# A change to a kernel

A Trainium2 kernel in Tile. Each change is traced through the code before it is run; then its result is given, and at the end why.

## The inputs

From the reference program:

~~~python
D_MODEL = 1024
BATCH = 1
SEQ = 512
DEPTH = 1
D_CONV = D_MODEL // 2
CONV_W = 3
D_RWKV = D_MODEL // 2
HEAD_SIZE = 64
N_HEADS = D_RWKV // HEAD_SIZE
DECAY_LORA = 64
ICLR_LORA = 64
GATE_LORA = 128
GN_EPS = 64e-5
D_FF = 2816
RMS_EPS = 1e-6
COLS_A = 3 * D_CONV
COLS_B = 3 * D_RWKV + DECAY_LORA + ICLR_LORA + GATE_LORA
COLS_G = 2 * D_MODEL
COLS_IN = COLS_A + COLS_B + COLS_G
SPLIT_B = [D_RWKV, 2 * D_RWKV, 3 * D_RWKV, 3 * D_RWKV + DECAY_LORA, 3 * D_RWKV + DECAY_LORA + ICLR_LORA]
_first_inputs = first_inputs
_narrow_inputs = first_inputs
DEPTH_2 = 2
GRID_W = 64
MIX_WIDTH = 2 * D_MODEL
FOURIER_WIDTH = MIX_WIDTH // 2
N_FOURIER_GROUPS = 4
FOURIER_GROUP = FOURIER_WIDTH // N_FOURIER_GROUPS
ATTN_WIDTH = MIX_WIDTH - FOURIER_WIDTH
HEAD_DIM = 128
N_Q_HEADS = ATTN_WIDTH // HEAD_DIM
N_KV_HEADS = 2
Q_PER_KV = N_Q_HEADS // N_KV_HEADS
KV_WIDTH = N_KV_HEADS * HEAD_DIM
Q_BLOCK = 128
ROPE_THETA = 10000.0
ROPE_AXIS_DIM = HEAD_DIM // 2
N_RNN_BLOCKS = 16
def setup_inputs(seed=0):
    out = dict(first_inputs(seed))
    for name, value in second_inputs(seed + 1).items():
        if name != "x":
            out[name + "_2"] = value
    return out
def setup_inputs(seed=0):
    import zlib
    import numpy as np
    out = dict(_drawn_inputs(seed))
    spreads = {}
    factors = {'even_norm_2': 8.0,
     'even_w_in_2': 5.885,
     'fourier_w_2': 5.977,
     'q_gain_2': 8.0,
     'k_gain_2': 8.0,
     'even_w_out_2': 5.898,
     'odd_norm_2': 64.0,
     'odd_w_in_2': 26.776,
     'conv_w_2': 27.6,
     'conv_b_2': 64.0,
     'gate_a_w_2': 64.0,
     'gate_a_b_2': 64.0,
     'gate_x_w_2': 60.144,
     'gate_x_b_2': 64.0,
     'rglru_lambda_2': 64.0,
     'odd_w_out_2': 26.592,
     'final_norm_2': 8.091}
    for name, (base, spread) in spreads.items():
        noise = np.random.default_rng([zlib.crc32(name.encode()), seed]).standard_normal(out[name].shape)
        drawn = base * np.exp(spread * noise) if base else spread * noise
        out[name] = __import__('jax').numpy.asarray(drawn.astype(out[name].dtype))
    for name, factor in factors.items():
        out[name] = (out[name] * factor).astype(out[name].dtype)
    return out
~~~

## The kernel

This version passes the check below. Parts that the changes do not touch are left out, as marked.

~~~python
import heapq
import numpy as np
import concourse.bass as bass
import concourse.tile as tile
from concourse import mybir
F32 = mybir.dt.float32
F32R = mybir.dt.float32r
AF = mybir.ActivationFunctionType
ALU = mybir.AluOpType
AX = mybir.AxisListType
# ... lines 11 to 21 stand in the diff
    ("ffn1_norm", 8), ("mix_norm", 8), ("ffn2_norm", 8), ("final_norm", 8),
    ("even_norm_2", 8), ("odd_norm_2", 8), ("final_norm_2", 8),
    ("mu_b", 14), ("conv_w", 12), ("w0", 4), ("a0", 4), ("k_k", 4), ("k_a", 4),
    ("r_k", 4), ("ln_x_w", 4), ("ln_x_b", 4),
    ("conv_w_2", 64), ("conv_b_2", 16), ("gate_a_b_2", 32), ("gate_x_b_2", 32),
# ... lines 27 to 33 left out
def _vec_cols(a):
    return np.ascontiguousarray(a).reshape(-1, 128).T
def _groups(w, kt, nc):
    k, n = w.shape
    return np.ascontiguousarray(
# ... lines 39 to 50 stand in the diff
    c = np.zeros((128, _NC), np.float64)
    p = np.arange(128)[:, None]
    q = np.arange(128)[None, :]
    same = (p // 64) == (q // 64)
    m = {
# ... lines 56 to 69 stand in the diff
    c[:, _COFF["reset"]:_COFF["reset"] + 512] = (np.arange(512) % 64 != 0)[None, :]
    return c.astype(np.float32)
def _rope_block():
    t = np.arange(512)
    row = (t // 64).astype(np.float32)
    col = (t % 64).astype(np.float32)
    inv = (np.float32(10000.0) ** (-np.arange(0, 64, 2, dtype=np.float32) / np.float32(64))).astype(np.float32)
    ar = (row[:, None] * inv[None]).astype(np.float32).astype(np.float64)
    ac = (col[:, None] * inv[None]).astype(np.float32).astype(np.float64)
    c = np.concatenate([np.cos(ar), np.cos(ar), np.cos(ac), np.cos(ac)], 1)
    s = np.concatenate([-np.sin(ar), np.sin(ar), -np.sin(ac), np.sin(ac)], 1)
    o = np.stack([c, s]).reshape(2, 4, 128, 128).transpose(2, 0, 1, 3)
    return np.ascontiguousarray(o).astype(np.float32)
def _dft1_block():
    c = np.arange(256)
    j = np.arange(256)
    ang = 2 * np.pi * ((c[:, None] * np.where(j < 129, j, j - 128)[None]) % 256) / 256
    t = np.where((j < 129)[None], np.cos(ang), np.sin(ang))
    return np.ascontiguousarray(t.reshape(2, 128, 256).transpose(1, 0, 2)).astype(np.float32)
def _dft2_block():
    s = np.arange(256)
    j = np.arange(256)
    sc = 1.0 / np.sqrt(512.0 * 256.0)
    out = np.zeros((2, 2, 256, 256))
# ... lines 94 to 97 left out
    out = out.reshape(2, 2, 2, 128, 256).transpose(3, 0, 1, 2, 4)
    return np.ascontiguousarray(out).astype(np.float32)
def layout(i):
    f = lambda n: np.asarray(i[n], dtype=np.float32)
    o = {}
    o["xT"] = np.ascontiguousarray(f("x")[0].T).reshape(8, 128, 512).transpose(1, 0, 2).copy()
    o["vec"] = np.ascontiguousarray(np.concatenate([_vec_cols(f(n)) for n, _ in _VECS], 1))
    o["cst"] = _const_block()
    for n in ("ffn1", "ffn2"):
        o[n + "_g"] = _groups(f(n + "_w_gate")[0], 8, 128)
        o[n + "_u"] = _groups(f(n + "_w_up")[0], 8, 128)
        wd = f(n + "_w_down")[0]
        o[n + "_d0"] = _down_groups(wd, 0, 8)
# ... lines 111 to 118 stand in the diff
    ei = f("even_w_in_2")[0]
    o["e_f"] = _groups(np.ascontiguousarray(ei[:, 0:2048]), 8, 128)
    o["e_qkv"] = _groups(np.ascontiguousarray(ei[:, 2048:3584]), 8, 256).reshape(6, 128, 2, 4, 256)
    o["e_ag"] = _groups(np.ascontiguousarray(ei[:, 3584:4608]), 8, 128)
    fw = f("fourier_w_2")[0]
    lowr = fw[:, 0:128]
    high = fw[:, [128] + list(range(255, 128, -1))]
    o["fw"] = np.ascontiguousarray(np.stack([lowr, high], 0).transpose(2, 0, 1, 3))
    qk = np.stack([f("q_gain_2")[0], f("k_gain_2")[0]], 0)
    o["qkg"] = np.ascontiguousarray(np.broadcast_to(qk[None], (128, 2, 128)))
# ... lines 129 to 135 left out
    gw = np.stack([f("gate_a_w_2")[0], f("gate_x_w_2")[0]], 0)
    gw = gw.reshape(4, 8, 2, 128, 128).transpose(1, 3, 2, 0, 4)
    o["gw"] = np.ascontiguousarray(gw)
# ... lines 139 to 142 left out
class Op:
    __slots__ = ("seq", "eng", "fn", "args", "kw", "cost", "lat", "prio", "deps", "succ", "nd",
                 "ready", "start", "end", "table", "ins", "touch", "__dict__")
def _mask(ap):
# ... lines 147 to 152 left out
    off = int(ap.offset)
# ... lines 154 to 157 left out
    for st, cnt in dims[1:]:
        if cnt == 1 or st == 0:
            continue
        if abs(st) == 1 and g > 1:
            lo = min(0, st * (cnt - 1))
            new = set()
            for q in pos:
                a = q + lo
# ... lines 166 to 168 left out
        else:
            pos = {q + st * i for q in pos for i in range(cnt)}
# ... lines 171 to 176 left out
class Rec:
# ... lines 178 to 187 left out
        self.near, self.wait = 400, 3000.0
# ... lines 189 to 191 left out
    def tile(self, ap, tag, slots, whole=False):
        self.tag[ap.tensor.name] = (tag, whole)
        self.size[tag] = slots
        return ap
    def add(self, eng, fn, args, kw, alts=()):
# ... lines 197 to 207 left out
        deps = {}
        touch = []
        for aps, wr in ((ins, False), (outs, True)):
            for ap in aps:
                nm, p0, p1, m = _mask(ap)
                if nm in self.tag and self.tag[nm][1]:
                    p0, p1, m = 0, 128, -1
# ... lines 215 to 223 left out
        o.deps = list(deps.values())
# ... lines 225 to 238 left out
    def copy(self, out, in_, engs=("scalar", "vector")):
        f = {"scalar": "copy", "vector": "tensor_copy"}
        a = [(e, f[e], (out, in_), {}) for e in engs]
        return self.add(*a[0], alts=a[1:])
    def tt(self, out, a, b, op, engs=("vector", "gpsimd")):
        l = [(e, "tensor_tensor", (out, a, b, op), {}) for e in engs]
        return self.add(*l[0], alts=l[1:])
    def schedule(self, hold=2000.0):
# ... lines 247 to 262 left out
        use = {t: np.zeros(n + 1, np.int32) for t in self.size}
        for nm, u in uses.items():
# ... lines 265 to 276 left out
        at = {e: 0.0 for e in engs}
# ... lines 278 to 289 left out
        mode, clock, win, loads = None, 0.5, 0, {}
# ... lines 291 to 316 left out
        while len(order) < n or ends:
            freed = False
            while ends and ends[0][0] <= now:
                _, _, o = heapq.heappop(ends)
# ... lines 321 to 326 left out
            while soon and soon[0][0] <= now:
                _, _, e, o = heapq.heappop(soon)
# ... lines 329 to 470 left out
        after = mybir.DependencyInfo(mybir.DependencyClass.NoSync, mybir.DependencyReason.DATA)
# ... lines 472 to 488 left out
    for st, cnt in reversed(list(ap.ap)[1:]):
# ... lines 490 to 500 left out
def _cost(o, outs, ins):
# ... lines 502 to 504 left out
    if o.eng == "tensor":
        if o.fn == "matmul":
            m = _elems(ins[0])
            k = int(ins[0].shape[0])
            up = lambda i: 32 if i <= 32 else 64 if i <= 64 else 128
# ... lines 510 to 543 left out
class Net:
    def __init__(self, tc, a, ctx, wbufs=(3, 4, 4), slots=76):
        self.tc, self.a = tc, a
        self.nc = self.rec = Rec(tc.nc)
        self.cp = ctx.enter_context(tc.tile_pool(name="cst", bufs=1))
        self.wp = ctx.enter_context(tc.tile_pool(name="wgt", bufs=1))
        self.wbufs = dict(zip(("raw", "wh", "wl"), wbufs))
        self.tp = ctx.enter_context(tc.tile_pool(name="act", bufs=1))
        self.sp = ctx.enter_context(tc.tile_pool(name="small", bufs=4))
        self.pm = ctx.enter_context(tc.tile_pool(name="pmm", bufs=8, space=PSUM))
        self.dp = ctx.enter_context(tc.tile_pool(name="dram", bufs=1, space=bass.MemoryType.DRAM))
# ... lines 555 to 559 left out
        self.cst = self.cp.tile([128, _NC], F32, name="cst")
# ... lines 561 to 563 left out
        nc.sync.dma_start(out=self.cst, in_=a["cst"])
        self.ident = self.c("ident")
        self.cr = {}
        for m in ("ones", "bones"):
            self.cr[m] = self.cp.tile([128, 128], F32R, name="r" + m)
            nc.vector.tensor_copy(self.cr[m], self.c(m))
        self.eps6 = self.cst[:, _COFF["eps"]:_COFF["eps"] + 1]
        self.epsg = self.cst[:, _COFF["eps"] + 1:_COFF["eps"] + 2]
        self.one = self.cst[:, _COFF["eps"] + 3:_COFF["eps"] + 4]
    def c(self, n, w=128):
        return self.cst[:, _COFF[n]:_COFF[n] + w]
# ... lines 575 to 577 left out
    def nm(self, p):
        self.n += 1
        return f"{p}{self.n}"
    def T(self, dt=F32, shape=(128, 512), p="t"):
        return self.rec.tile(self.tp.tile(list(shape), dt, tag="t", name=self.nm(p), bufs=self.slots),
                             "t", self.slots)
    def sm(self, n, tag=None, bufs=None):
        tag, bufs = tag or f"s{n}", bufs or 8
        return self.rec.tile(self.sp.tile([128, n], F32, tag=tag, name=self.nm("s"), bufs=bufs), tag, bufs)
    def P(self, shape=(128, 512)):
        return self.rec.tile(self.pm.tile(list(shape), F32, tag="m", name=self.nm("pm")), "m", 8, True)
    def W(self, shape=(128, 512)):
        return self.rec.tile(self.pm.tile(list(shape), F32, tag="m", name=self.nm("pw")), "m", 8, True)
    def wt(self, shape, dt, tag):
        n = self.wbufs[tag]
        return self.rec.tile(self.wp.tile(list(shape), dt, tag=tag, name=self.nm(tag), bufs=n), tag, n)
    def run(self):
# ... lines 595 to 602 stand in the diff
            o = self.nc.sync.dma_start(out=self.x[k], in_=ap[:, k])
            if after is not None:
                o.deps.append(after)
    def store_x(self):
        t = self.dp.tile([128, 8, 512], F32, name=self.nm("xd"))
# ... lines 608 to 610 left out
    def wload(self, ap, shape):
        nc = self.nc
        raw = self.wt(shape, F32, "raw")
        nc.sync.dma_start(out=raw, in_=ap)
        h = self.wt(shape, F32R, "wh")
        l = self.wt(shape, F32R, "wl")
        nc.copy(h, raw)
        nc.vector.tensor_tensor(l, raw, h.bitcast(F32), ALU.subtract)
        return h, l
    def group(self, name, g):
# ... lines 621 to 623 left out
        return self.wload(ap[g], ap.shape[1:])
    def wload_low(self, ap, low, shape):
        nc = self.nc
        raw = self.wt(shape, F32, "raw")
        nc.sync.dma_start(out=raw, in_=ap)
# ... lines 629 to 631 left out
        nc.copy(h, raw)
        return h, l
    def put_low(self, n):
        for name, g in self.later[:n]:
            ap = self.a[name]
            self.rec.bias = self.behind
            _, l = self.wload(ap[g], ap.shape[1:])
            t = self.dp.tile(list(ap.shape[1:]), F32, name=self.nm("low"))
            self.nc.sync.dma_start(out=t, in_=l.bitcast(F32))
            self.rec.bias = 0
            self.low[name, g] = t
        self.later = self.later[n:]
    def group_tm(self, g):
        return [self.wload(self.a["e_qkv"][g][:, i], (128, 4, 256)) for i in range(2)]
    def mm3(self, out, wh, wl, xh, xl, start, stop):
        nc = self.nc
        nc.tensor.matmul(out, wh, xh, start=start, stop=False)
        nc.tensor.matmul(out, wh, xl, start=False, stop=False)
        nc.tensor.matmul(out, wl, xh, start=False, stop=stop)
    def gemm(self, out, w, xs, m=0, start=True, stop=True):
        h, l = w
        n = len(xs)
        for k, (xh, xl) in enumerate(xs):
            self.mm3(out, h[:, k, m * 128:(m + 1) * 128], l[:, k, m * 128:(m + 1) * 128], xh, xl,
                     start and k == 0, stop and k == n - 1)
    def split(self, src, dt_shape=(128, 512)):
        h = self.T(F32R, dt_shape, "h")
        l = self.T(F32R, dt_shape, "l")
        self.nc.copy(h, src)
        self.nc.vector.tensor_tensor(l, src, h.bitcast(F32), ALU.subtract)
        return h, l
# ... lines 663 to 701 left out
        self.rec.bias = self.late
# ... lines 703 to 705 left out
        self.rec.bias = 0
        return xs, rstd
    def ffn(self, n):
# ... lines 709 to 711 left out
        for ch, nk in enumerate((8, 8, 6)):
            hs = []
            for gi in range(g0, g0 + nk):
                wg = self.group(n + "_g", gi)
                pg = self.P()
                self.gemm(pg, wg, xs)
# ... lines 718 to 721 left out
                nc.vector.tensor_tensor(t, pg, rstd, ALU.mult)
# ... lines 723 to 726 left out
                hs.append(self.split(u))
# ... lines 728 to 730 left out
            for m in range(8):
                wd = self.group(f"{n}_d{ch}", m)
# ... lines 733 to 736 left out
                if ch < 2:
# ... lines 738 to 755 left out
    def _mixer(self):
        nc = self.nc
        V, G, A, PE = nc.vector, nc.gpsimd, nc.scalar, nc.tensor
# ... lines 759 to 764 left out
        lo = {}
        for t in (24, 25):
            lo[t] = self._shifted(t, self._w_in(t))
        tw = lo[24]
        A.activation(tw[0:64], tw[0:64], AF.Tanh)
        self.tw = self.split(tw)
# ... lines 771 to 784 stand in the diff
            c = self.T()
            V.tensor_tensor(c, self._w_in(4 + j), self.rstd, ALU.mult)
            u = self.T()
            V.tensor_tensor(u, self._w_in(8 + j), self.rstd, ALU.mult)
            nc.tt(c, c, u, ALU.mult)
# ... lines 790 to 795 left out
            nc.tt(o, o, b, ALU.mult)
            ya.append(self.split(o))
# ... lines 798 to 823 left out
        self.pair_out(*p.pop(0))
# ... lines 825 to 827 left out
        self.pair_out(*p.pop(1))
        p[3] = pair(3)
        out_a(2)
        self.pair_out(*p.pop(2))
        out_a(3)
        gates(1, 5)
        self.pair_out(*p.pop(3))
        gates(5, 8)
        ms = []
        for h in range(4):
            w = self.group("w_out_b", h)
            for m in range(2):
# ... lines 840 to 843 left out
                G.tensor_tensor(gb[i], gb[i], ga[i], ALU.add)
                ms.append(self.split(gb[i]))
        self.load_x(xd, self.rec.ops[-1])
# ... lines 847 to 849 left out
            self.gemm(ps, w, ms)
            V.tensor_tensor(self.x[g], self.x[g], ps, ALU.add)
    def pair(self, j, rF, kF, vF):
        nc = self.nc
# ... lines 854 to 871 stand in the diff
        V.tensor_tensor_scan(cs, self.cst[:, _COFF["reset"]:_COFF["reset"] + 512], sw, 0.0, op0=ALU.mult, op1=ALU.add)
        csm = self.T()
        V.tensor_tensor(ch(csm), ch(cs), ch(cs)[:, :, 31:32].to_broadcast([128, 8, 64]), ALU.subtract)
        F = self.sm(8)
        V.tensor_copy(F[:, 7:8], csm[:, 511:512])
        V.tensor_tensor(F[:, 0:7].unsqueeze(2), ch(csm)[:, 0:7, 63:64], ch(cs)[:, 1:8, 31:32], ALU.add)
        G.tensor_tensor(sw, csm, sw, ALU.subtract)
        A.activation(sw, sw, AF.Exp, scale=KAPPA)
        eR = self.T()
        A.activation(eR, csm, AF.Exp, scale=KAPPA)
        A.activation(csm, csm, AF.Exp, scale=-KAPPA)
        eB = csm
        A.activation(F, F, AF.Exp, scale=KAPPA)
        q = self.T()
        A.activation(q, kF, AF.Square, scale=v("k_k", j))
        ss = self.P()
        self.fold(ss, "bones", q)
# ... lines 889 to 893 left out
        AR = [self.T(shape=(128, 2, 2, 128), p="ar") for _ in range(2)]
        BK = [self.T(shape=(128, 2, 2, 128), p="bk") for _ in range(2)]
        tv = lambda t, h: t[:, 256 * h:256 * h + 256].rearrange("p (a i) -> p a i", a=2)
        for h in range(2):
            V.scalar_tensor_tensor(AR[h][:, :, 0], tv(rn, h), -1.0, tv(sw, h), op0=ALU.mult, op1=ALU.mult)
            G.tensor_tensor(AR[h][:, :, 1], tv(rF, h), tv(eR, h), ALU.mult)
        V.tensor_tensor(rn, rn, ic, ALU.mult)
        for h in range(2):
            V.tensor_tensor(BK[h][:, :, 0], tv(rn, h), tv(eB, h), ALU.mult)
        V.tensor_scalar(ic, ic, v("k_a", j), self.oka[:, j:j + 1], op0=ALU.mult, op1=ALU.add)
        G.tensor_tensor(kF, kF, ic, ALU.mult)
        for h in range(2):
            G.tensor_tensor(BK[h][:, :, 1], tv(kF, h), tv(eB, h), ALU.mult)
        V.scalar_tensor_tensor(rF, rF, v("r_k", j), kF, op0=ALU.mult, op1=ALU.mult)
        pb = self.P()
# ... lines 909 to 918 stand in the diff
        ch = lambda t: t.rearrange("p (c i) -> p c i", c=8)
        BH = [self.T(p="bh"), self.T(p="kh")]
        for i in range(2):
            for h in range(2):
                G.tensor_tensor(BH[i][:, 256 * h:256 * h + 256].rearrange("p (a c i) -> p a c i", a=2, c=2),
                                BK[h][:, :, i].rearrange("p a (c i) -> p a c i", c=2),
                                F[:, 4 * h:4 * h + 4].rearrange("p (a c) -> p a c", a=2).unsqueeze(3)
                                .to_broadcast([128, 2, 2, 64]), ALU.mult)
        dF = self.T(p="dF")
        G.tensor_tensor(ch(dF), self.c("i64", 64).unsqueeze(1).to_broadcast([128, 8, 64]),
                        F.unsqueeze(2).to_broadcast([128, 8, 64]), ALU.mult)
        pv = self.W((128, 4, 128))
        for t in range(4):
# ... lines 932 to 981 stand in the diff
        V.tensor_reduce(v8, y2, axis=AX.X, op=ALU.add)
        V.tensor_scalar(v8, v8, 1.0 / 64, 64e-5, op0=ALU.mult, op1=ALU.add)
        r8 = self.sm(8)
        A.activation(r8, v8, AF.Sqrt)
# ... lines 986 to 991 left out
        V.tensor_tensor(yc, yc, r8.unsqueeze(2).to_broadcast([128, 8, 64]), ALU.mult)
        pt = self.W((128, 4, 128))
        yt = yc.rearrange("p (a h) i -> p a (h i)", h=2)
        for t in range(4):
            PE.transpose(pt[:, t], yt[:, t], self.ident)
        o = self.T(p="yo")
        V.tensor_scalar(o, pt.rearrange("p a i -> p (a i)"), v("ln_x_w", j), v("ln_x_b", j), op0=ALU.mult, op1=ALU.add)
        G.tensor_tensor(o, o, bon, ALU.add)
        G.tensor_tensor(o, o, gF, ALU.mult)
# ... lines 1001 to 1126 stand in the diff
        nc = self.nc
        V, G, A, PE = nc.vector, nc.gpsimd, nc.scalar, nc.tensor
        x = self.x
        g12 = self.sp.tile([128, 8], F32, tag="g12", name="g12", bufs=1)
        o1, o2 = _VOFF["final_norm"], _VOFF["even_norm_2"]
# ... lines 1132 to 1143 left out
        pt = self.W((128, 4, 128))
        for t in range(4):
            PE.transpose(pt[:, t], rstd[:, t * 128:(t + 1) * 128], self.ident)
# ... lines 1147 to 1152 left out
        d1h, d1l = self.split(d1, (128, 2, 256))
        d2h, d2l = [], []
        for tr in range(2):
            d2r = self.wt((128, 2, 2, 256), F32, "raw")
            nc.sync.dma_start(out=d2r, in_=self.a["dft2"][:, tr])
            hl = [self.split(d2r[:, e], (128, 2, 256)) for e in range(2)]
            d2h.append([h for h, _ in hl])
            d2l.append([l for _, l in hl])
        fw = []
        for gp in range(2):
            fwr = self.wt((128, 2, 2, 256), F32, "raw")
            nc.sync.dma_start(out=fwr, in_=self.a["fw"][:, :, 2 * gp:2 * gp + 2])
            gs = slice(0, 2)
            p = self.T(shape=(128, 2, 256))
            m = self.T(shape=(128, 2, 256))
            G.tensor_tensor(p, fwr[:, 0, gs], fwr[:, 1, gs], ALU.add)
            G.tensor_tensor(m, fwr[:, 1, gs], fwr[:, 0, gs], ALU.subtract)
# ... lines 1170 to 1173 left out
        for g in range(4):
            fs = []
            for m in range(2):
# ... lines 1177 to 1181 left out
                fs.append(self.split(f))
            pp = []
            for tp in range(2):
                ps = self.P((128, 2, 256))
                for tt in range(2):
                    sl = slice((2 * tp + tt) * 128, (2 * tp + tt) * 128 + 128)
# ... lines 1188 to 1207 left out
            pq = seq(c2, 1)
# ... lines 1209 to 1216 left out
            for m in range(2):
                wg = self.group("e_f", 8 + 2 * g + m)
                pg = self.P()
                self.gemm(pg, wg, xs)
                sg = self.T()
# ... lines 1222 to 1297 left out
        for tp in range(2):
# ... lines 1299 to 1301 left out
        vT = []
        for tp in range(2):
# ... lines 1304 to 1310 left out
        at = []
        for g in range(4):
            qt, cq = rot(g, qtab)
            V.tensor_scalar(cq, cq, 128.0 ** -0.5, None, op0=ALU.mult)
            for hh in range(2):
# ... lines 1316 to 1318 left out
                pa = self.P()
# ... lines 1320 to 1325 left out
                for tp in range(2):
                    pts = [self.W((128, 2, 2, 128)) for _ in range(2)]
                    for tt in range(2):
                        t = 2 * tp + tt
                        sl = slice(t * 128, t * 128 + 128)
# ... lines 1331 to 1334 left out
                        cc = cq[:, 2 * t + hh:2 * t + hh + 1]
# ... lines 1336 to 1353 left out
    def gemm_tm(self, out, w, xs, t):
        sl = slice(t * 128, t * 128 + 128)
# ... lines 1356 to 1359 left out
    def odd(self):
        nc = self.nc
        V, G, A, PE = nc.vector, nc.gpsimd, nc.scalar, nc.tensor
# ... lines 1363 to 1367 left out
        ng, ab, z, z2, sr, c8, n8, n16 = [t32(n) for n in ("ng", "ab", "z", "z2", "sr", "c8", "n8", "n16")]
        V.tensor_scalar(ng, lam, -1.0, None, op0=ALU.mult)
        V.tensor_tensor(ab, lam, ng, ALU.max)
        A.activation(ab, ab, AF.Exp, scale=-1.0)
        V.tensor_scalar(z, ab, 2.0, None, op0=ALU.add)
# ... lines 1373 to 1380 left out
        V.tensor_scalar(sr, sr, 16.0, None, op0=ALU.mult)
        V.tensor_scalar(ng, ng, 0.0, 8.0, op0=ALU.max, op1=ALU.mult)
# ... lines 1383 to 1455 left out
        def out(ys):
# ... lines 1457 to 1460 left out
            for hf in range(2):
                sl = slice(256 * hf, 256 * hf + 256)
# ... lines 1463 to 1485 left out
    def last_norm(self, hf):
        nc = self.nc
        V, G, A, PE = nc.vector, nc.gpsimd, nc.scalar, nc.tensor
# ... lines 1489 to 1500 left out
        on = self.c("ones")
# ... lines 1502 to 1563 left out
~~~

## The check

Each version is built for the chip and then run in the instruction-level simulator with its race detector on. The run must end, and the outputs must be finite and agree with the reference within bounds. A version can fail by a data race, a semaphore race, a deadlock, NaN or inf, wrong values, a read of memory that it has not written, or a refusal by the build. The simulator fills memory that was never written with NaN and refuses most reads of bytes that still belong to an earlier tile. Tile gives a tile its slot at its first write; tiles of one tag take their slots in the order in which the code first writes them, while other ready work may be reordered; a deadlock over slots is found when the kernel is built.

## Change 1, to the kernel above

~~~diff
--- before.py
+++ after.py
@@ -11,11 +11,11 @@
 PSUM = bass.MemoryType.PSUM
 S = 512
 D = 1024
-_PI = 128 * 128 + 128
-def _mats(t, tp):
-    return bass.AP(tensor=t.tensor, offset=t.offset + 4 * tp * _PI, ap=[[128, 128], [_PI, 4], [1, 128]])
+_CH = 64 * 64 + 64
+def _mats(t, c):
+    return bass.AP(tensor=t.tensor, offset=t.offset + c * _CH, ap=[[64, 64], [2 * _CH, 8], [1, 64]])
 def _diag(t, r0, nr):
-    return bass.AP(tensor=t.tensor, offset=t.offset + r0 * 128, ap=[[32 * 128 + 32, 32], [128, nr], [1, 32]])
+    return bass.AP(tensor=t.tensor, offset=t.offset + r0 * 64, ap=[[16 * 64 + 16, 64], [64, nr], [1, 16]])
 KT = 8
 KAPPA = -0.6065306597126334
 _VECS = [
@@ -39,12 +39,14 @@
         w.reshape(kt, 128, n // nc, nc).transpose(2, 1, 0, 3))
 def _down_groups(w, k0, nk, nc=128):
     return _groups(np.ascontiguousarray(w[k0 * 128:(k0 + nk) * 128]), nk, nc)
-_CST = ["ident", "ones", "bones", "mS", "mST"]
+_CST = ["ident", "ones", "bones"]
 _COFF = {n: i * 128 for i, n in enumerate(_CST)}
 _COFF["i64"] = len(_CST) * 128
 _COFF["mI"] = _COFF["i64"] + 64
-_COFF["e32"] = _COFF["mI"] + 64
-_COFF["eps"] = _COFF["e32"] + 256
+_COFF["mST"] = _COFF["mI"] + 64
+_COFF["m16"] = _COFF["mST"] + 64
+_COFF["e16"] = _COFF["m16"] + 64
+_COFF["eps"] = _COFF["e16"] + 128
 _COFF["reset"] = _COFF["eps"] + 4
 _NC = _COFF["reset"] + 512
 def _const_block():
@@ -56,14 +58,15 @@
         "ident": p == q,
         "ones": np.ones((128, 128)),
         "bones": same,
-        "mS": same & (p < q),
-        "mST": same & (q < p),
     }
     for n in _CST:
         c[:, _COFF[n]:_COFF[n] + 128] = m[n]
     c[:, _COFF["i64"]:_COFF["i64"] + 64] = (p % 64) == np.arange(64)[None, :]
     c[:, _COFF["mI"]:_COFF["mI"] + 64] = (p % 64) <= np.arange(64)[None, :]
-    c[:, _COFF["e32"]:_COFF["e32"] + 256] = np.repeat(np.eye(32).reshape(4, 256), 32, 0)
+    w = np.arange(64)[None, :]
+    c[:, _COFF["mST"]:_COFF["mST"] + 64] = w < p % 64
+    c[:, _COFF["m16"]:_COFF["m16"] + 64] = (w // 32 == p % 64 // 32) & (w % 32 < 16) & (p % 32 >= 16)
+    c[:, _COFF["e16"]:_COFF["e16"] + 128] = np.repeat(np.eye(16).reshape(2, 128), 64, 0)
     c[:, _COFF["eps"]] = 1e-6
     c[:, _COFF["eps"] + 1] = 64e-5
     c[:, _COFF["eps"] + 3] = 1.0
@@ -111,8 +114,9 @@
         o[n + "_d1"] = _down_groups(wd, 8, 8)
         o[n + "_d2"] = _down_groups(wd, 16, 6)
     o["w_in"] = _groups(f("w_in")[0], 8, 128)
-    lo = np.stack([np.concatenate([f("w_decay_up")[0], f("w_iclr_up")[0]], 0), f("w_gate_up")[0]], 1)
-    o["lora"] = np.ascontiguousarray(lo)
+    z = np.zeros((64, 512), np.float32)
+    lo = [np.concatenate([f("w_decay_up")[0], z], 0), np.concatenate([z, f("w_iclr_up")[0]], 0), f("w_gate_up")[0]]
+    o["lora"] = np.ascontiguousarray(np.stack(lo, 0))
     o["w_out_a"] = _groups(f("w_out_a")[0], 4, 256)
     o["w_out_b"] = _groups(f("w_out_b")[0], 4, 256)
     o["w_o"] = _groups(f("w_o")[0], 8, 128)
@@ -595,8 +599,7 @@
         self.rec.schedule()
         self.rec.emit(self.tc)
     def D(self, p):
-        t = self.rec.tile(self.dp.tile([8, _PI], F32, name=self.nm(p)), "dram", 99, True)
-        return t
+        return self.rec.tile(self.dp.tile([16, _CH], F32, name=self.nm(p)), "dram", 99, True)
     def load_x(self, ap, after=None):
         self.x = [self.T(p="x") for _ in range(KT)]
         for k in range(KT):
@@ -771,14 +774,18 @@
         sg = self.T()
         A.activation(sg, lo[25], AF.Sigmoid)
         self.sg = self.split(sg)
-        self.lw = self.wload(self.a["lora"], (128, 2, 512))
-        zero = self.T(shape=(128, 4, 128), p="z")
+        self.lw = []
+        for i in range(3):
+            raw = self.T()
+            nc.sync.dma_start(out=raw, in_=self.a["lora"][i])
+            self.lw.append(self.split(raw))
+        zero = self.T(shape=(128, 8, 64), p="z")
         G.memset(zero, 0.0)
         self.dab = [self.D("dab") for _ in range(2)]
         self.dtt = [self.D("dtt") for _ in range(2)]
         for i in range(2):
-            for tp in range(2):
-                nc.sync.dma_start(out=_mats(self.dtt[i], tp), in_=zero)
+            for c in range(2):
+                nc.sync.dma_start(out=_mats(self.dtt[i], c), in_=zero[64 * c:64 * c + 64])
         self.ys = []
         ya, ga, gb = [], [], []
         def conv(j):
@@ -854,18 +861,18 @@
         V, G, A, PE = nc.vector, nc.gpsimd, nc.scalar, nc.tensor
         v = self.v
         ch = lambda t: t.rearrange("p (c i) -> p c i", c=8)
-        lwh, lwl = self.lw
         cols = slice(j * 128, j * 128 + 128)
         pw = self.P()
-        self.mm3(pw, lwh[0:64, 0, cols], lwl[0:64, 0, cols], self.tw[0][0:64], self.tw[1][0:64], True, True)
+        lw = [[t[:, cols] for t in hl] for hl in self.lw]
+        self.mm3(pw, *lw[0], *self.tw, True, True)
         sw = self.T()
         A.activation(sw, pw, AF.Sigmoid, bias=v("w0", j))
         pa = self.P()
-        self.mm3(pa, lwh[64:128, 0, cols], lwl[64:128, 0, cols], self.tw[0][64:128], self.tw[1][64:128], True, True)
+        self.mm3(pa, *lw[1], *self.tw, True, True)
         ic = self.T()
         A.activation(ic, pa, AF.Sigmoid, bias=v("a0", j))
         pg = self.P()
-        self.mm3(pg, lwh[:, 1, cols], lwl[:, 1, cols], self.sg[0], self.sg[1], True, True)
+        self.mm3(pg, *lw[2], *self.sg, True, True)
         gF = self.T(p="g")
         A.copy(gF, pg)
         cs = self.T()
@@ -909,10 +916,10 @@
         self.fold(pb, "bones", rF)
         bon = self.T(p="bon")
         V.tensor_tensor(bon, vF, pb, ALU.mult)
-        ab = [self.chunk_ab(AR[tp], BK[tp]) for tp in range(2)]
-        TTs = self.inverse32(ab, j)
-        return j, AR, BK, F, vF, ab, TTs, bon, gF
-    def pair_out(self, j, AR, BK, F, vF, ab, TTs, bon, gF):
+        ab = self.chunk_ab(AR, BK)
+        TT = self.inverse16(ab, j)
+        return j, AR, BK, F, vF, ab, TT, bon, gF
+    def pair_out(self, j, AR, BK, F, vF, ab, TT, bon, gF):
         nc = self.nc
         V, G, A, PE = nc.vector, nc.gpsimd, nc.scalar, nc.tensor
         v = self.v
@@ -932,50 +939,40 @@
             PE.transpose(pv[:, t], vF[:, t * 128:(t + 1) * 128], self.ident)
         vT = self.T(shape=(128, 4, 128), p="vT")
         A.copy(vT, pv)
-        zb = [self.T(shape=(128, 4, 128), p="zb") for _ in range(2)]
-        for z in zb:
-            G.memset(z, 0.0)
-        zc = lambda c: zb[c // 4][:, c % 4]
-        st = []
-        for tp in range(2):
-            st.append(self.batch(AR[tp], BK[tp], BH, dF, vT, tp, ab[tp], TTs[tp]))
-        for tp in range(2):
-            MT, N, _, _ = st[tp]
-            for c in range(4):
-                cc = 4 * tp + c
-                if cc == 7:
-                    break
-                if cc == 0:
-                    for hh in range(2):
-                        r = slice(hh * 64, hh * 64 + 64)
-                        A.copy(zc(1)[r, r], N[r, 0])
-                    continue
-                pz = self.W((128, 64))
-                for hh in range(2):
-                    r = slice(hh * 64, hh * 64 + 64)
-                    PE.matmul(pz[r], MT[r, c], zc(cc)[r, r], start=True, stop=True)
-                for hh in range(2):
-                    r = slice(hh * 64, hh * 64 + 64)
-                    V.tensor_tensor(zc(cc + 1)[r, r], pz[r], N[r, c], ALU.add)
-        py = self.W((128, 4, 128))
-        for tp in range(2):
-            _, _, QG, Rh = st[tp]
-            for tt in range(2):
-                t = 2 * tp + tt
+        st = self.batch(AR, BK, BH, dF, vT, ab, TT)
+        py = [self.W((128, 4, 64)) for _ in range(2)]
+        for t in range(4):
+            for hh in range(2):
                 for c in range(2):
                     r = slice(c * 64, c * 64 + 64)
-                    last = t == 0 and c == 0
-                    for hh in range(2):
-                        PE.matmul(py[r, t, hh * 64:hh * 64 + 64], QG[hh][r, 1, tt, 0:64],
-                                  vT[r, t, hh * 64:hh * 64 + 64], start=hh == 0, stop=last and hh == 1)
-                    if not last:
-                        PE.matmul(py[r, t], Rh[:, tt, c * 64:c * 64 + 64], zc(2 * t + c), start=False, stop=True)
-        yv = py.rearrange("p a (h i) -> p (a h) i", h=2)
+                    o = PE.matmul(py[hh][r, t], st[t // 2][2][hh][r, 1, t % 2, 0:64], vT[r, t, hh * 64:hh * 64 + 64],
+                                  start=t == 0, stop=False)
+        zb = self.T(shape=(128, 8, 64), p="zb")
+        for cc in range(7):
+            MT, N, _, _ = st[cc // 4]
+            c = cc % 4
+            if cc == 0:
+                A.copy(zb[:, 1], N[:, 0])
+                continue
+            pz = self.W((128, 64))
+            for hh in range(2):
+                r = slice(hh * 64, hh * 64 + 64)
+                PE.matmul(pz[r], MT[r, c], zb[r, cc], start=True, stop=True).deps.append(o)
+            V.tensor_tensor(zb[:, cc + 1], pz, N[:, c], ALU.add)
+        for cc in (2, 1, 3, 4, 5, 6, 7):
+            t, c = cc // 2, cc % 2
+            for hh in range(2):
+                r = slice(hh * 64, hh * 64 + 64)
+                PE.matmul(py[hh][c * 64:c * 64 + 64, t], st[t // 2][3][r, t % 2, c * 64:c * 64 + 64],
+                          zb[r, cc], start=False, stop=cc > 5)
         s8 = self.sm(8)
-        V.tensor_reduce(s8, yv, axis=AX.X, op=ALU.add)
+        yc = self.T(shape=(128, 8, 64), p="yc")
+        for hh in range(2):
+            V.tensor_reduce(s8[:, 4 * hh:4 * hh + 4], py[hh], axis=AX.X, op=ALU.add)
         V.tensor_scalar(s8, s8, 1.0 / 64, None, op0=ALU.mult)
-        yc = self.T(shape=(128, 8, 64), p="yc")
-        V.tensor_tensor(yc, yv, s8.unsqueeze(2).to_broadcast([128, 8, 64]), ALU.subtract)
+        for hh in range(2):
+            V.tensor_tensor(yc.rearrange("p (a h) i -> p h a i", h=2)[:, hh], py[hh],
+                            s8[:, 4 * hh:4 * hh + 4].unsqueeze(2).to_broadcast([128, 4, 64]), ALU.subtract)
         y2 = self.T(shape=(128, 8, 64), p="y2")
         A.activation(y2, yc, AF.Square)
         v8 = self.sm(8)
@@ -1001,126 +998,153 @@
         self.ys.append(self.split(o))
     def chunk_ab(self, AR, BK):
         V, PE = self.nc.vector, self.nc.tensor
-        X = [self.W((128, 2, 128)) for _ in range(2)]
-        for tt in range(2):
-            for hh in range(2):
-                r = slice(hh * 64, hh * 64 + 64)
-                PE.matmul(X[hh][:, tt], BK[r, tt, 0], AR[r, tt, 0], start=True, stop=True)
-        ab = self.T(shape=(128, 4, 128), p="ab")
-        b2 = lambda m: m.unsqueeze(1).to_broadcast([128, 2, 128])
+        X = [self.W((128, 4, 64)) for _ in range(2)]
+        for tp in range(2):
+            for tt in range(2):
+                for hh in range(2):
+                    for cc in range(2):
+                        r, k = slice(hh * 64, hh * 64 + 64), slice(cc * 64, cc * 64 + 64)
+                        PE.matmul(X[hh][k, 2 * tp + tt], AR[tp][r, tt, 0, k], BK[tp][r, tt, 0, k], start=True, stop=True)
+        ab = self.T(shape=(128, 8, 64), p="ab")
+        av = ab.rearrange("p (a h t) s -> p h a t s", a=2, h=2)
         for hh in range(2):
-            V.tensor_tensor(ab[:, 2 * hh:2 * hh + 2], X[hh], b2(self.c("mS")), ALU.mult)
+            V.tensor_tensor(av[:, hh], X[hh].rearrange("p (a t) s -> p a t s", a=2),
+                            self.c("mST", 64).unsqueeze(1).unsqueeze(1).to_broadcast([128, 2, 2, 64]), ALU.mult)
         return ab
-    def inverse32(self, ab, j):
+    def inverse16(self, ab, j):
         nc = self.nc
         V = nc.vector
         dab, dtt = self.dab[j % 2], self.dtt[j % 2]
+        for c in range(2):
+            nc.sync.dma_start(out=_mats(dab, c), in_=ab[64 * c:64 * c + 64])
+        n = self.T(p="n16")[:, 0:256].rearrange("p (t k) -> p t k", t=16)
+        for g in range(2):
+            nc.sync.dma_start(out=n[64 * g:64 * g + 64], in_=_diag(dab, 0, 16))
+        V.memset(n.rearrange("p t k -> p (t k)")[:, 0:256:17], 1.0)
+        uq = self.T(p="u16")
+        U = uq[:, 0:128].rearrange("p (r t) -> p r t", r=8)
+        q = uq[:, 128:256]
+        V.tensor_copy(U, self.c("e16").rearrange("p (r t) -> p r t", r=8))
+        for t in range(1, 16):
+            p = q[:, 0:8 * t + 8].rearrange("p (r k) -> p r k", r=8)
+            V.tensor_tensor(p, U[:, :, 0:t + 1], n[:, t:t + 1, 0:t + 1].to_broadcast([128, 8, t + 1]), ALU.mult)
+            V.tensor_reduce(U[:, :, t:t + 1].rearrange("p r o -> p (r o)"), p, axis=AX.X, op=ALU.add)
+        for g in range(2):
+            nc.sync.dma_start(out=_diag(dtt, 8 * g, 8), in_=U[64 * g:64 * g + 64])
+        t = self.T(shape=(128, 8, 64), p="TT")
+        for c in range(2):
+            nc.sync.dma_start(out=t[64 * c:64 * c + 64], in_=_mats(dtt, c))
+        return t
+    def inverse64(self, ab, TT):
+        nc = self.nc
+        V, A, PE = nc.vector, nc.scalar, nc.tensor
+        f = lambda t: t.rearrange("p m i -> p (m i)")
+        a16 = self.T(shape=(128, 8, 64), p="a16")
+        nc.tt(a16, ab, self.c("m16", 64).unsqueeze(1).to_broadcast([128, 8, 64]), ALU.mult)
+        for lvl in range(2):
+            b = ab if lvl else a16
+            T = self.T(shape=(128, 8, 64), p="TN")
+            V.transpose(out=f(T), in_=f(TT))
+            p1 = self.W((128, 8, 64))
+            for m in range(8):
+                for c in range(2):
+                    k = slice(64 * c, 64 * c + 64)
+                    PE.matmul(p1[k, m], b[k, m], TT[k, m], start=True, stop=True)
+            x1 = self.T(shape=(128, 8, 64), p="XT")
+            A.copy(x1, p1)
+            p2 = self.W((128, 8, 64))
+            for m in range(8):
+                for c in range(2):
+                    k = slice(64 * c, 64 * c + 64)
+                    PE.matmul(p2[k, m], x1[k, m], T[k, m], start=True, stop=True)
+            if lvl:
+                for h in (0, 64):
+                    V.tensor_tensor(T[h + 32:h + 64, :, 0:32], T[h + 32:h + 64, :, 0:32], p2[h + 32:h + 64, :, 0:32], ALU.add)
+            else:
+                V.tensor_tensor(T, T, p2, ALU.add)
+                TT = self.T(shape=(128, 8, 64), p="TT")
+                V.transpose(out=f(TT), in_=f(T))
+        return T
+    def batch(self, AR, BK, BH, dF, vT, ab, TT):
+        nc = self.nc
+        V, G, A, PE = nc.vector, nc.gpsimd, nc.scalar, nc.tensor
+        q4 = [(hh, cc) for hh, cc in ((0, 0), (1, 1), (0, 1), (1, 0))]
+        sl = lambda i: slice(i * 64, i * 64 + 64)
+        mI = self.c("mI", 64).unsqueeze(1).to_broadcast([128, 4, 64])
+        mST = self.c("mST", 64).unsqueeze(1).to_broadcast([128, 2, 64])
+        RR = [[self.T(shape=(128, 2, 2, 128), p="R") for _ in range(2)] for _ in range(2)]
+        ak, aT = [], []
         for tp in range(2):
-            nc.sync.dma_start(out=_mats(dab, tp), in_=ab[tp])
-        N = []
-        for i in range(2):
-            n = self.T(shape=(128, 16, 32), p="n32")
-            for g in range(4):
-                nc.sync.dma_start(out=n[32 * g:32 * g + 32], in_=_diag(dab, 16 * i, 16))
-            V.memset(n.rearrange("p k t -> p (k t)")[:, 16 * i:16 * i + 33 * 15 + 1:33], 1.0)
-            N.append(n)
-        U = self.T(p="u32")[:, 0:256].rearrange("p (r t) -> p r t", r=8)
-        q = self.T(p="q32")
-        V.tensor_copy(U, self.cst[:, _COFF["e32"]:_COFF["e32"] + 256].rearrange("p (r t) -> p r t", r=8))
-        for t in range(1, 32):
-            p = q[:, 0:8 * t + 8].rearrange("p (r k) -> p r k", r=8)
-            for i in range(2):
-                k0, k1 = 16 * i, min(t + 1, 16 * i + 16)
-                if k0 < k1:
-                    V.tensor_tensor(p[:, :, k0:k1], U[:, :, k0:k1],
-                                    N[i][:, 0:k1 - k0, t:t + 1].rearrange("p k o -> p o k").to_broadcast([128, 8, k1 - k0]),
-                                    ALU.mult)
-            V.tensor_reduce(U[:, :, t:t + 1].rearrange("p r o -> p (r o)"), p, axis=AX.X, op=ALU.add)
-        for g in range(4):
-            nc.sync.dma_start(out=_diag(dtt, 8 * g, 8), in_=U[32 * g:32 * g + 32])
-        out = []
+            xy = [self.W((128, 6, 64)) for _ in range(2)]
+            for tt in range(2):
+                for i in range(2):
+                    for hh, cc in q4:
+                        PE.matmul(xy[hh][sl(cc), 2 * i + tt], BK[tp][sl(hh), tt, i, sl(cc)], AR[tp][sl(hh), tt, 1, sl(cc)],
+                                  start=True, stop=True)
+                for hh, cc in q4:
+                    PE.matmul(xy[hh][sl(cc), 4 + tt], AR[tp][sl(hh), tt, 0, sl(cc)], BK[tp][sl(hh), tt, 1, sl(cc)],
+                              start=True, stop=True)
+            t = self.T(p="ak")[:, 0:256].rearrange("p (q s) -> p q s", q=4)
+            for hh in range(2):
+                V.tensor_tensor(RR[tp][hh].rearrange("p i t s -> p (i t) s")[:, :, 0:64], xy[hh][:, 0:4], mI, ALU.mult)
+                V.tensor_tensor(t[:, 2 * hh:2 * hh + 2], xy[hh][:, 4:6], mST, ALU.mult)
+            ak.append(t)
         for tp in range(2):
-            t = self.T(shape=(128, 4, 128), p="TT")
-            nc.sync.dma_start(out=t, in_=_mats(dtt, tp))
-            out.append(t)
-        return out
-    def batch(self, AR, BK, BH, dF, vT, tp, ab, TT):
-        nc = self.nc
-        V, G, A, PE = nc.vector, nc.gpsimd, nc.scalar, nc.tensor
-        c = self.c
-        b4 = lambda m: m.unsqueeze(1).to_broadcast([128, 4, 128])
-        b2 = lambda m: m.unsqueeze(1).to_broadcast([128, 2, 128])
-        ak = self.T(shape=(128, 4, 128), p="ak")
-        RR = [self.T(shape=(128, 2, 2, 128), p="R") for _ in range(2)]
-        mI = c("mI", 64).unsqueeze(1).to_broadcast([128, 4, 64])
-        for hh in range(2):
-            px = self.W((128, 512))
-            x = px[:, 0:256].rearrange("p (i t s) -> p i t s", i=2, t=2)
-            y = px[:, 256:512].rearrange("p (t s) -> p t s", t=2)
-            r = slice(hh * 64, hh * 64 + 64)
+            pa = self.W((128, 2, 128))
+            pb = self.W((128, 2, 2, 128))
             for tt in range(2):
-                for cc in range(2):
-                    k = slice(cc * 64, cc * 64 + 64)
-                    for i in range(2):
-                        PE.matmul(x[k, i, tt], BK[r, tt, i, k], AR[r, tt, 1, k], start=True, stop=True)
-                PE.matmul(y[:, tt], AR[r, tt, 0], BK[r, tt, 1], start=True, stop=True)
-            V.tensor_tensor(RR[hh].rearrange("p i t s -> p (i t) s")[:, :, 0:64],
-                            x.rearrange("p i t s -> p (i t) s"), mI, ALU.mult)
-            V.tensor_tensor(ak[:, 2 * hh:2 * hh + 2], y, b2(c("mST")), ALU.mult)
-        pa = self.W((128, 2, 128))
-        pb = self.W((128, 2, 2, 128))
-        for tt in range(2):
-            t = 2 * tp + tt
-            PE.transpose(pa[:, tt], AR[:, tt, 0], self.ident)
-            for i in range(2):
-                PE.transpose(pb[:, i, tt], BH[i][:, t * 128:(t + 1) * 128], self.ident)
-        aTRh = self.T(shape=(128, 2, 2, 128), p="aT")
-        aT, Rh = aTRh[:, 0], aTRh[:, 1]
-        A.copy(aT, pa)
-        for hh in range(2):
-            A.copy(RR[hh][:, :, :, 64:128], pb[:, :, :, hh * 64:hh * 64 + 64])
-        T = self.T(shape=(128, 4, 128), p="TN")
-        V.transpose(out=T.rearrange("p a i -> p (a i)"), in_=TT.rearrange("p a i -> p (a i)"))
-        p1 = self.W((128, 4, 32))
-        p2 = self.W((128, 4, 32))
-        x1 = self.T(p="XT")[:, 0:128].rearrange("p (q i) -> p q i", q=4)
-        for b in (0, 64):
-            lo, up = slice(b, b + 32), slice(b + 32, b + 64)
-            for q in range(4):
-                PE.matmul(p1[up, q], ab[lo, q, up], T[lo, q, lo], start=True, stop=True)
-            A.copy(x1[up], p1[up])
-        for b in (0, 64):
-            lo, up = slice(b, b + 32), slice(b + 32, b + 64)
-            for q in range(4):
-                PE.matmul(p2[up, q], TT[up, q, up], x1[up, q], start=True, stop=True)
-            V.tensor_tensor(T[up, :, lo], T[up, :, lo], p2[up], ALU.add)
-        for hh in range(2):
-            pd = self.W((128, 2, 128))
-            for tt in range(2):
-                PE.matmul(pd[:, tt], T[:, 2 * hh + tt], RR[hh][:, 0, tt], start=True, stop=True)
-            A.copy(RR[hh][:, 0], pd)
-        for hh in range(2):
-            pq = self.W((128, 2, 128))
-            for tt in range(2):
-                PE.matmul(pq[:, tt], ak[:, 2 * hh + tt], RR[hh][:, 0, tt], start=True, stop=True)
-            V.tensor_tensor(RR[hh][:, 1], RR[hh][:, 1], pq, ALU.add)
-        MN = self.T(shape=(128, 2, 4, 64), p="MN")
-        MT, N = MN[:, 0], MN[:, 1]
+                t = 2 * tp + tt
+                PE.transpose(pa[:, tt], AR[tp][:, tt, 0], self.ident)
+                for i in range(2):
+                    PE.transpose(pb[:, i, tt], BH[i][:, t * 128:(t + 1) * 128], self.ident)
+            t = self.T(shape=(128, 2, 2, 128), p="aT")
+            A.copy(t[:, 0], pa)
+            aT.append(t)
+            for hh in range(2):
+                A.copy(RR[tp][hh][:, :, :, 64:128], pb[:, :, :, hh * 64:hh * 64 + 64])
+        T = self.inverse64(ab, TT)
+        for tp in range(2):
+            pd = self.W((128, 4, 128))
+            for hh in range(2):
+                for tt in range(2):
+                    q = 2 * hh + tt
+                    for cc in range(2):
+                        PE.matmul(pd[sl(cc), q], T[sl(cc), 4 * tp + q], RR[tp][hh][sl(cc), 0, tt], start=True, stop=True)
+            for hh in range(2):
+                A.copy(RR[tp][hh][:, 0], pd[:, 2 * hh:2 * hh + 2])
+        for tp in range(2):
+            pq = self.W((128, 4, 128))
+            for hh in range(2):
+                for tt in range(2):
+                    q = 2 * hh + tt
+                    for cc in range(2):
+                        PE.matmul(pq[sl(cc), q], ak[tp][sl(cc), q], RR[tp][hh][sl(cc), 0, tt], start=True, stop=True)
+            for hh in range(2):
+                V.tensor_tensor(RR[tp][hh][:, 1], RR[tp][hh][:, 1], pq[:, 2 * hh:2 * hh + 2], ALU.add)
         ch = lambda t: t.rearrange("p t (c i) -> p c t i", c=2)
         cc4 = lambda t: t.rearrange("p (t c) i -> p c t i", c=2)
         dv = dF.rearrange("p (t c i) -> p c t i", t=4, c=2)
-        for cc in range(2):
-            k = slice(cc * 64, cc * 64 + 64)
-            pm = self.W((128, 2, 192))
-            for hh in range(2):
-                r = slice(hh * 64, hh * 64 + 64)
-                for tt in range(2):
-                    PE.matmul(pm[r, tt, 0:128], aT[k, tt, r], RR[hh][k, 0, tt], start=True, stop=True)
-                    PE.matmul(pm[r, tt, 128:192], RR[hh][k, 1, tt, 64:128], vT[k, 2 * tp + tt, r], start=True, stop=True)
-            V.tensor_tensor(ch(Rh)[:, cc], pm[:, :, 0:64], ch(AR[:, :, 1])[:, cc], ALU.add)
-            V.tensor_tensor(cc4(MT)[:, cc], pm[:, :, 64:128], dv[:, cc, 2 * tp:2 * tp + 2], ALU.add)
-            A.copy(cc4(N)[:, cc], pm[:, :, 128:192])
-        return MT, N, RR, Rh
+        out = []
+        for tp in range(2):
+            MN = self.T(shape=(128, 2, 4, 64), p="MN")
+            MT, N = MN[:, 0], MN[:, 1]
+            pm = [self.W((128, 2, 192)) for _ in range(2)]
+            for tt in range(2):
+                for hh, cc in q4:
+                    R = RR[tp][hh]
+                    PE.matmul(pm[cc][sl(hh), tt, 0:128], aT[tp][sl(cc), 0, tt, sl(hh)], R[sl(cc), 0, tt], start=True, stop=True)
+                for hh, cc in q4:
+                    R = RR[tp][hh]
+                    PE.matmul(pm[cc][sl(hh), tt, 128:192], R[sl(cc), 1, tt, 64:128], vT[sl(cc), 2 * tp + tt, sl(hh)],
+                              start=True, stop=True)
+            Rh = aT[tp][:, 1]
+            for cc in range(2):
+                V.tensor_tensor(cc4(MT)[:, cc], pm[cc][:, :, 64:128], dv[:, cc, 2 * tp:2 * tp + 2], ALU.add)
+                A.copy(cc4(N)[:, cc], pm[cc][:, :, 128:192])
+            for cc in range(2):
+                V.tensor_tensor(ch(Rh)[:, cc], pm[cc][:, :, 0:64], ch(AR[tp][:, :, 1])[:, cc], ALU.add)
+            out.append((MT, N, RR[tp], Rh))
+        return out
     def even(self):
         self._even()
     def _even(self):
~~~

### Trace

1. Hunks in order.
- `_mats`/`_diag`: DRAM patterns for 16 matrices of 64×64, pitch `_CH` = 4160; 64 diagonal blocks of 16×16.
- Constants: `mS` is dropped; `mST` (64 wide), `m16` and `e16` are new.
- `lora`: three [128,512] planes, two of them zero-padded; `D` becomes [16,4160].
- `_mixer`: `lw` comes from tag "t" tiles; `dtt` is zeroed by partition halves.
- `pair`: LoRA matmuls with K=128; `chunk_ab`, `inverse16`.
- `pair_out`: two `py` PSUM tiles, a single `zb`, a new group-norm layout for `s8`.
- `chunk_ab`, `inverse16`, `inverse64`, `batch`: 64×64 matmuls into `X`, `xy`, `p1`, `p2`, `pd`, `pq`, `pm` (tag "m").

2. DRAM bounds. The tensor holds 16·4160 = 66560 elements. The last element of `_mats(t,1)` is 4160 + 63·64 + 14·4160 + 63 = 66495. The last of `_diag(dtt,8,8)` is 512 + 63·1040 + 7·64 + 15 = 66495. Four blocks span 4·1040 = 4160, so block i lies in matrix i//4 at diagonal position i%4. `dab` is written for c=0,1 before `_diag(dab,0,16)` reads it. The off-diagonal part of `dtt` holds the zeros of `zero`, and only the diagonals are rewritten. All accesses are in bounds and written first.

3. LoRA. `self.tw` is the `split` of the whole tile `lo[24]`, so rows 64:128 are written. The zero weight rows cancel the unwanted half: plane 0 uses the tanh rows, plane 1 the iclr rows. `split` gives F32R h and l, as `mm3` expects. The six `lw` tiles stay live in a tag of 76 slots; the peak count depends on scheduler lines that are left out.

4. `chunk_ab`. `X[hh][k, 2*tp+tt]` = ARᵀ·BK, partition t, free s, masked by `mST` (s < t%64), so it is strictly lower triangular. `av` puts it at m = 4·tp + 2·hh + tt. `T[sl(cc), 4 * tp + q]` with `q = 2 * hh + tt` uses the same index. The row tile is hh, and each hh has its own bank.

5. `inverse16`. `n[i,t,k]` = A[t,k] of block i, with the diagonal set to 1 by the stride-17 memset (0, 17, …, 255). `e16` gives partition half g the rows 8g..8g+7 of the identity. For t=1: U[r,1] = U[r,0]·A[1,0] + U[r,1]. For t=15: the sum runs over k ≤ 15, and `p` takes 128 columns, exactly `q`. So U[r,t] = Tinv[t,r], the transpose, as the name TT says. Both halves of `n` are loaded.

6. `inverse64`, level 0. The 32×32 block transpose of a 16-block-diagonal TT gives T. p1 = a16ᵀ·TT = (T·a16)ᵀ, and p2 = T·a16·T, which is the lower-left 16 block inside each 32 block, as `m16` selects. Level 1: p1 = (T·A)ᵀ and p2 = T·A·T. Rows 32:64, columns 0:32 give T22·A21·T11, and only that block is added. The algebra holds.

7. Do `p1` and `p2` put two row tiles into one bank? `p1 = self.W((128, 8, 64))` is 512 fp32, one bank. For m=0, c=0 the operands `b[0:64]`, `TT[0:64]` sit in row tile 0 and the output goes to partitions 0:64. For c=1 the operands start at 64 and the output goes to 64:128. These are different row tiles in one bank, back to back on TensorE. The Trainium skill, "PSUM — Partial Sum Buffer", quotes the vendor's guide that different row tiles may not access one bank at the same time. Its measurements place the collision at bank × quadrant and find other engine pairs clean across quadrants. Here the quadrants are disjoint (0–1 against 2–3) on every trip, and in `pd` and `pq` as well. The removed `py[r, t, hh*64:…]` loop wrote this pattern too: operands at `r` = c·64, output at `r`, one bank. That only supports the quadrant reading; a bank-level conflict remains possible.

8. `xy[hh]` takes operands at `sl(hh)`, one row tile per bank, and six 64-wide slots make 1536 B. All slots 0..5 are written for both cc. `pm[cc]` takes operands at `sl(cc)`, one row tile per bank, 1536 B.

9. `py[hh]`, first loop: operands at c·64, output at c·64. `start=t == 0` clears only the quadrants written, so c=0 and c=1 each open their own group. t=1..3 overwrite columns whose bits are clear. The final loop has operands at row tile hh and outputs at c·64, so for hh=0, c=1 row tile 0 writes quadrants 2–3, which row tile 64 wrote in the first loop. The `pz` matmuls carry `.deps.append(o)`. `zb[:,2]` comes from `pz` through VectorE, so cc=2, issued first, follows the completion of `o`. cc=1 is issued after cc=2 on `py`, so behind the same wait. That ordering covers the hazard, provided the left-out scheduler keeps the writes of `py` in order. Chunk 0 gets no state term, and `zb[:,0]` is never read.

10. `zb`: cc=0 writes slot 1; cc=1 reads 1 and writes 2; cc=6 writes 7. `pz[r]` has row tile hh and output quadrants hh, as before. `pz` is read whole after both halves are written.

11. Group-norm mean. `s8[:, 4*hh:4*hh+4]` holds index 4h+a. The subtract reads the same slice and writes `yc` at (a h), which matches `yt`. `v8` and `r8` are computed from `yc` and agree with that layout.

12. Does the new `yc` survive? The hunk adds lines above the context line `V.tensor_scalar(s8, s8, 1.0 / 64 …)` and removes the old `yc = self.T(...)` and `V.tensor_tensor(yc, yv, …)`. No `yv` is left and the scale is applied once. The removed constants `mS` and `e32` were read only in removed lines among those printed.

13. PSUM slots. `batch` opens two `xy` per tp, then `pa` and `pb`, then `p1`/`p2` in sequence, one `pd` and one `pq` per tp, and two `pm` per tp. `py` holds two banks plus `pz` while the recurrence runs. `pv` is freed after the copy to `vT`. No chain needs more than about four of eight banks. Engines are legal: GpSimd touches only SBUF (`a16`, `zero`), each VectorE op has at most one PSUM input, and two-SBUF-input ops start at the same partition. The level-1 add starts at partition 32 or 96 with 32 partitions.

14. Weighing. No certain fault was found in values, bounds or first writes. The possible faults, in rank: a bank conflict between row tiles in `p1`/`p2`/`pd`/`pq`, closed by the disjoint output `k`; the `py` final loop, the riskiest new access, closed by `.deps.append(o)` and the order (2, 1, …); slot pressure in tag "t". The forecast is a pass.

Verdict before the run: it passes the check (chance of passing: 66 in 100).

### Result

The version passed the check.

## Why change 1 passed

A near version failed with a data race:

~~~text
PsumBankConflict: PSUM bank conflict (core 0): PE WRITE(pw718_795) and the earlier PE WRITE(pw718_795) both use PSUM bank 4, partitions 0-31, and nothing orders them: the earlier instruction is PE instruction #1867 and engine PE is only synchronized with PE instructions through #1840. PSUM collision: two Tensor Engine matmuls from different row tiles (stationary operands at SBUF partitions 0 and 64, tiling mode 64x64) write the same PSUM bank quadrant (partitions 0-63 and 0-63) without ordering. The PE array runs different row tiles of one tiling mode concurrently; on trn2 this is NRT error 1004 (PSUM_COLLISION) at 4 or more fp32 columns per matmul and silently wrong sums at 1-2 columns.
[cut]
~~~

From that version to this one:

~~~diff
--- before.py
+++ after.py
@@ -941,11 +941,11 @@
         A.copy(vT, pv)
         st = self.batch(AR, BK, BH, dF, vT, ab, TT)
-        py = self.W((128, 4, 128))
+        py = [self.W((128, 4, 64)) for _ in range(2)]
         for t in range(4):
             for hh in range(2):
                 for c in range(2):
                     r = slice(c * 64, c * 64 + 64)
-                    PE.matmul(py[r, t, hh * 64:hh * 64 + 64], st[t // 2][2][hh][r, 1, t % 2, 0:64],
-                              vT[r, t, hh * 64:hh * 64 + 64], start=t == 0 and hh == 0, stop=False)
+                    o = PE.matmul(py[hh][r, t], st[t // 2][2][hh][r, 1, t % 2, 0:64], vT[r, t, hh * 64:hh * 64 + 64],
+                                  start=t == 0, stop=False)
         zb = self.T(shape=(128, 8, 64), p="zb")
         for cc in range(7):
@@ -958,18 +958,20 @@
             for hh in range(2):
                 r = slice(hh * 64, hh * 64 + 64)
-                PE.matmul(pz[r], MT[r, c], zb[r, cc], start=True, stop=True)
+                PE.matmul(pz[r], MT[r, c], zb[r, cc], start=True, stop=True).deps.append(o)
             V.tensor_tensor(zb[:, cc + 1], pz, N[:, c], ALU.add)
-        for cc in range(1, 8):
+        for cc in (2, 1, 3, 4, 5, 6, 7):
             t, c = cc // 2, cc % 2
             for hh in range(2):
                 r = slice(hh * 64, hh * 64 + 64)
-                PE.matmul(py[c * 64:c * 64 + 64, t, hh * 64:hh * 64 + 64], st[t // 2][3][r, t % 2, c * 64:c * 64 + 64],
-                          zb[r, cc], start=False, stop=True)
-        yv = py.rearrange("p a (h i) -> p (a h) i", h=2)
+                PE.matmul(py[hh][c * 64:c * 64 + 64, t], st[t // 2][3][r, t % 2, c * 64:c * 64 + 64],
+                          zb[r, cc], start=False, stop=cc > 5)
         s8 = self.sm(8)
-        V.tensor_reduce(s8, yv, axis=AX.X, op=ALU.add)
+        yc = self.T(shape=(128, 8, 64), p="yc")
+        for hh in range(2):
+            V.tensor_reduce(s8[:, 4 * hh:4 * hh + 4], py[hh], axis=AX.X, op=ALU.add)
         V.tensor_scalar(s8, s8, 1.0 / 64, None, op0=ALU.mult)
-        yc = self.T(shape=(128, 8, 64), p="yc")
-        V.tensor_tensor(yc, yv, s8.unsqueeze(2).to_broadcast([128, 8, 64]), ALU.subtract)
+        for hh in range(2):
+            V.tensor_tensor(yc.rearrange("p (a h) i -> p h a i", h=2)[:, hh], py[hh],
+                            s8[:, 4 * hh:4 * hh + 4].unsqueeze(2).to_broadcast([128, 4, 64]), ALU.subtract)
         y2 = self.T(shape=(128, 8, 64), p="y2")
         A.activation(y2, yc, AF.Square)
@@ -997,5 +999,5 @@
     def chunk_ab(self, AR, BK):
         V, PE = self.nc.vector, self.nc.tensor
-        X = self.W((128, 8, 64))
+        X = [self.W((128, 4, 64)) for _ in range(2)]
         for tp in range(2):
             for tt in range(2):
@@ -1003,7 +1005,10 @@
                     for cc in range(2):
                         r, k = slice(hh * 64, hh * 64 + 64), slice(cc * 64, cc * 64 + 64)
-                        PE.matmul(X[k, 4 * tp + 2 * hh + tt], AR[tp][r, tt, 0, k], BK[tp][r, tt, 0, k], start=True, stop=True)
+                        PE.matmul(X[hh][k, 2 * tp + tt], AR[tp][r, tt, 0, k], BK[tp][r, tt, 0, k], start=True, stop=True)
         ab = self.T(shape=(128, 8, 64), p="ab")
-        V.tensor_tensor(ab, X, self.c("mST", 64).unsqueeze(1).to_broadcast([128, 8, 64]), ALU.mult)
+        av = ab.rearrange("p (a h t) s -> p h a t s", a=2, h=2)
+        for hh in range(2):
+            V.tensor_tensor(av[:, hh], X[hh].rearrange("p (a t) s -> p a t s", a=2),
+                            self.c("mST", 64).unsqueeze(1).unsqueeze(1).to_broadcast([128, 2, 2, 64]), ALU.mult)
         return ab
     def inverse16(self, ab, j):
@@ -1067,23 +1072,21 @@
         sl = lambda i: slice(i * 64, i * 64 + 64)
         mI = self.c("mI", 64).unsqueeze(1).to_broadcast([128, 4, 64])
-        mST = self.c("mST", 64).unsqueeze(1).to_broadcast([128, 4, 64])
+        mST = self.c("mST", 64).unsqueeze(1).to_broadcast([128, 2, 64])
         RR = [[self.T(shape=(128, 2, 2, 128), p="R") for _ in range(2)] for _ in range(2)]
         ak, aT = [], []
         for tp in range(2):
-            x = self.W((128, 2, 4, 64))
+            xy = [self.W((128, 6, 64)) for _ in range(2)]
             for tt in range(2):
                 for i in range(2):
                     for hh, cc in q4:
-                        PE.matmul(x[sl(cc), hh, 2 * i + tt], BK[tp][sl(hh), tt, i, sl(cc)], AR[tp][sl(hh), tt, 1, sl(cc)],
+                        PE.matmul(xy[hh][sl(cc), 2 * i + tt], BK[tp][sl(hh), tt, i, sl(cc)], AR[tp][sl(hh), tt, 1, sl(cc)],
                                   start=True, stop=True)
-            y = self.W((128, 4, 64))
-            for tt in range(2):
                 for hh, cc in q4:
-                    PE.matmul(y[sl(cc), 2 * hh + tt], AR[tp][sl(hh), tt, 0, sl(cc)], BK[tp][sl(hh), tt, 1, sl(cc)],
+                    PE.matmul(xy[hh][sl(cc), 4 + tt], AR[tp][sl(hh), tt, 0, sl(cc)], BK[tp][sl(hh), tt, 1, sl(cc)],
                               start=True, stop=True)
+            t = self.T(p="ak")[:, 0:256].rearrange("p (q s) -> p q s", q=4)
             for hh in range(2):
-                V.tensor_tensor(RR[tp][hh].rearrange("p i t s -> p (i t) s")[:, :, 0:64], x[:, hh], mI, ALU.mult)
-            t = self.T(p="ak")[:, 0:256].rearrange("p (q s) -> p q s", q=4)
-            V.tensor_tensor(t, y, mST, ALU.mult)
+                V.tensor_tensor(RR[tp][hh].rearrange("p i t s -> p (i t) s")[:, :, 0:64], xy[hh][:, 0:4], mI, ALU.mult)
+                V.tensor_tensor(t[:, 2 * hh:2 * hh + 2], xy[hh][:, 4:6], mST, ALU.mult)
             ak.append(t)
         for tp in range(2):
~~~

The change turns many of the 128-wide matmuls into 64×64 ones whose stationary operands start at partition 0 or 64, so two row tiles can meet in one PSUM bank. The deciding rule is in the near version's message: two matmuls from different row tiles of one tiling mode may not write the same bank quadrant without ordering. The Trainium skill, "PSUM — Partial Sum Buffer", reports that collision as measured, but also quotes the vendor's guide forbidding it for the whole bank, which is wider than the message.

The near version wrote `X[k, 4 * tp + 2 * hh + tt]` from `AR[tp][r, tt, 0, k]`: for cc=0, hh=0 and hh=1 read from partitions 0 and 64 and both write partitions 0–63 of one tile. That matches "partitions 0 and 64" and "partitions 0-63 and 0-63". Both writes name the one tile `pw718_795`, which is likely `X`, though the message does not say which tile it is in the code; the single `x`, `y` and `py` had the same pattern.

`X = [self.W((128, 4, 64)) for _ in range(2)]` gives each hh its own bank, as `xy[hh]` does. In `py[hh]` both row tiles still write one quadrant across the two loops; `.deps.append(o)` and the order (2, 1, …) route that through VectorE's `zb`. A version lacking only those: not run. `p1`, `p2`, `pd`, `pq` and `pz` share a bank across disjoint quadrants; the pass settles nothing about that on the chip.

The trace in hindsight. Steps 4, 8 and 9 decided it: one bank per row tile for `X`, `xy`, `pm`, and the `zb` chain for `py`. In step 13, "No chain needs more than about four of eight banks" is an estimate, not a count, and it rested on left-out scheduler lines, as did the slot peak in step 3 and the write order in step 9. The result settles the slot doubt of step 3 and, for the simulator, the bank-level doubt of step 7; the message confirms the quadrant reading there.

To carry over. When matmuls are cut into tiles whose stationary operands start at different partitions, list row tile, bank and output quadrants for each one. Two row tiles of one tiling mode may not write one bank quadrant without an ordering between the writes; here separate PSUM tiles, or an ordering through another engine, keep them apart.
